# A change to a kernel

A Trainium2 kernel in raw Bass. Each change is traced through the code before it is run; then its result is given, and at the end why.

## The inputs

From the reference program:

~~~python
D_MODEL = 1024
BATCH = 1
SEQ = 512
DEPTH = 1
CONV_CH = D_MODEL
CONV_WIDTH = 31
N_HEADS = 16
HEAD_DIM = 64
ATTN_DIM = N_HEADS * HEAD_DIM
DILATION_GROUPS = ((128, 1), (512, 4), (2048, 16))
ATTN_BLOCK = 128
D_FF = 2816
FFN_CONV_WIDTH = 3
EPS = 1e-6
SPLITS = (2 * CONV_CH, 2 * CONV_CH + ATTN_DIM, 2 * CONV_CH + 2 * ATTN_DIM, 2 * CONV_CH + 3 * ATTN_DIM)
IN_COLS = 2 * CONV_CH + 3 * ATTN_DIM + 2 * D_MODEL
DEPTH_2 = 2
CHUNK = 64
Q_BLOCK = 128
N_MIXERS = 3
HEAD_DIM_2 = D_MODEL // N_HEADS
INNER = N_HEADS * HEAD_DIM_2
IDX_HEADS = 8
IDX_DIM = 64
TOPK_MAX = 256
DIFF_HEADS = N_HEADS // 2
DIFF_DIM = HEAD_DIM_2
ROPE_THETA = 10000.0
LN_EPS = 1e-5
RMS_EPS = 1e-5
ALPHA = (2.0 * DEPTH_2) ** 0.25
BETA = (8.0 * DEPTH_2) ** -0.25
A_IN = 4 * INNER + IDX_HEADS * IDX_DIM + IDX_HEADS + IDX_DIM
B_IN = 4 * INNER
C_IN = 4 * INNER
_drawn_inputs = setup_inputs
def setup_inputs(seed=0):
    out = dict(first_inputs(seed))
    for name, value in second_inputs(seed + 1).items():
        if name != "x":
            out[name + "_2"] = value
    return out
def setup_inputs(seed=0):
    import zlib
    import numpy as np
    out = dict(_drawn_inputs(seed))
    spreads = {}
    factors = {'gate_b': 8.0, 'conv_b': 3.847, 'q_norm_g': 3.914, 'k_norm_g': 3.407, 'ffn_conv_b': 3.867}
    for name, (base, spread) in spreads.items():
        noise = np.random.default_rng([zlib.crc32(name.encode()), seed]).standard_normal(out[name].shape)
        drawn = base * np.exp(spread * noise) if base else spread * noise
        out[name] = __import__('jax').numpy.asarray(drawn.astype(out[name].dtype))
    for name, factor in factors.items():
        out[name] = (out[name] * factor).astype(out[name].dtype)
    return out
~~~

## The kernel

This version passes the check below. Parts that the changes do not touch are left out, as marked.

~~~python
from contextlib import ExitStack
import concourse.bass as bass
import numpy as np
from concourse import mybir
F32 = mybir.dt.float32
F32R = mybir.dt.float32r
ALU = mybir.AluOpType
ACT = mybir.ActivationFunctionType
AX = mybir.AxisListType
P = 128
SEQ = 512
TT = SEQ // P
D = 1024
KT = D // P
HEADS = 16
HD = 64
PAIRS = HEADS // 2
CW = 31
# ... lines 19 to 23 left out
CHUNK = 64
EPS = 1e-6
LN_EPS = 1e-5
ALPHA = 4.0 ** 0.25
SLAB = KT * P
SLOTS = 4
BIG = 1e30
MARK = -3e38
# ... lines 32 to 37 stand in the diff
    ("qk_b", 2), ("v_b", 8), ("stick", 3 * PAIRS - 2), ("out_b", 8),
]
SLAB0, _n = {}, 0
for _name, _count in PHASES:
    SLAB0[_name] = _n
    _n += _count
SLABS = _n
SLAB_END = {name: SLAB0[name] + count for name, count in PHASES}
TILES = [
    ("glu", 16), ("qkv", 20), ("early", 4), ("v_tail", 4), ("conv_out", 8), ("gates", 12), ("attn_out", 8), ("w_out", 8),
    ("up", 2 * FT), ("down", 8), ("idx", 6), ("q2", 8), ("x_idx", 5), ("kv2", 16), ("g2", 8), ("out_a", 8),
    ("qk_b", 2), ("v_b", 8), ("stick", 3 * PAIRS - 2), ("out_b", 8),
]
TILE0, _n = {}, 8
for _name, _count in TILES:
    TILE0[_name] = _n
# ... lines 54 to 67 left out
def quarters(fill, first):
    at, out = 4 * first, {}
    for i, row in enumerate(fill):
# ... lines 71 to 75 left out
B_QUARTERS, B_SLABS = quarters(B_FILL, B_EARLY)
A_GATES = [(0, 0), (1, 4), (0, 1), (0, 2), (1, 5), (0, 3), (0, 4), (1, 6), (0, 5), (0, 6), (1, 7), (0, 7)]
assert A_SLABS == 16 - A_EARLY == len(A_GATES) and B_SLABS == 8
def slabs_done(table, i, q):
    return [n for n, part in table[i, q] if part == 3]
PROB_AT = [0, P, 3 * P, 6 * P]
PT_BLOCKS = 13
# ... lines 83 to 90 stand in the diff
              cos=TT * 32, sin=TT * 32)
SMALL = dict(ln_g=KT, ln_b=KT, g1=KT, gate_b=2 * KT, conv_b=KT, conv_g=KT, qg=1, kg=1, g2=KT, conv_w=KT * CW,
             fw=2 * FT * FCW, fb=2 * FT)
def columns(widths):
    at, out = 0, {}
    for name, w in widths.items():
        out[name] = slice(at, at + w)
        at += w
    return out, at
C_AT, C_W = columns(CONSTS)
S_AT, S_W = columns(SMALL)
def program(nc, x, wstream, consts, small, lnv, out):
    with ExitStack() as ctx:
        def fixed(name, shape, dt=F32):
            return ctx.enter_context(nc.sbuf_tensor(name, shape, dt))
        sems = {}
        def sem(name):
            if name not in sems:
                sems[name] = ctx.enter_context(nc.semaphore(name))
            return sems[name]
        PSUM = ctx.enter_context(nc.psum_tensor("PSUM", [P, 8, SEQ], F32))
        W_HI = fixed("W_HI", [P, SLOTS, SLAB], F32R)
# ... lines 113 to 131 stand in the diff
        with nc.sbuf_tensor("O_HI", [P, TT, D], F32R) as O_HI:
            with nc.sbuf_tensor("O_LO", [P, TT, D], F32R) as O_LO:
                pass
        QKV = tmp("QKV", [P, 3, TT, D])
        with nc.sbuf_tensor("HEAD_BIAS", [P, 2, SEQ], F32) as HEAD_BIAS:
            pass
        with nc.sbuf_tensor("TRIANGLE", [P, 3, P], F32R) as TRIANGLE:
            with nc.sbuf_tensor("REST_EVEN", [P, 2, 3 * P], F32) as REST_EVEN:
                pass
        MASK = tmp("MASK", [P, MB_W])
        conv = scope.enter_context(ExitStack())
# ... lines 143 to 149 stand in the diff
        QK_SQ = conv.enter_context(nc.sbuf_tensor("QK_SQ", [P, 2, D], F32))
        CONV_HI = conv.enter_context(nc.sbuf_tensor("CONV_HI", [P, KT, SEQ], F32R))
        CONV_SQ = CONV_IN[:, :, 0:SEQ]
        conv.close()
        att = scope.enter_context(ExitStack())
        def attention_buffer(name, shape, dt=F32):
            return att.enter_context(nc.sbuf_tensor(name, shape, dt))
# ... lines 157 to 166 left out
        att.close()
        ix = scope.enter_context(ExitStack())
        def index_buffer(name, shape, dt=F32):
            return ix.enter_context(nc.sbuf_tensor(name, shape, dt))
# ... lines 171 to 181 left out
        ix.close()
        stick = scope.enter_context(ExitStack())
        def stick_buffer(name, shape, dt=F32):
            return stick.enter_context(nc.sbuf_tensor(name, shape, dt))
        STICK_QK_HI = stick_buffer("STICK_QK_HI", [P, 2, 2, SEQ], F32R)
        STICK_QK_LO = stick_buffer("STICK_QK_LO", [P, 2, 2, SEQ], F32R)
        STICK_V = stick_buffer("STICK_V", [P, TT, 2, P], F32R)
        STICK_V_PARTS = STICK_V[:, :, :, :].rearrange("p t h (a d) -> p t (h a) d", d=HD)
        STICK_V_HI, STICK_V_LO = STICK_V_PARTS[:, :, 0:4:3, :], STICK_V_PARTS[:, :, 1:3, :]
        LOW_PRODUCTS = stick_buffer("LOW_PRODUCTS", [P, SEQ])
        TAKEN = stick_buffer("TAKEN", [P, 2, 10 * P])
        REST_ODD = stick_buffer("REST_ODD", [P, 2, SEQ])
        with nc.sbuf_tensor("NORM_GAINS", [P, 2, D], F32) as NORM_GAINS:
            pass
        WT_HI = stick_buffer("WT_HI", [P, 2, PT_BLOCKS, P], F32R)
        WT_LO = stick_buffer("WT_LO", [P, 2, PT_BLOCKS, P], F32R)
        norm_stats = stick_buffer("norm_stats", [P, TT, 2, 6])
        mean_var = stick_buffer("mean_var", [P, TT, 2])
        stick.close()
        scope.close()
# ... lines 202 to 209 stand in the diff
        def rest(q):
            return REST_ODD if q % 2 else REST_EVEN
        def wt_block(wt, q):
            return wt[:, 0:2, q:4 * q + 1:3, :]
        def wt_turned(q):
            n = (q + 1) * P
            if q < 2:
# ... lines 217 to 222 left out
        def o_part(k):
            return slice(k * P, (k + 1) * P)
# ... lines 225 to 227 left out
        w_neg, slab_done = sem("w_neg"), sem("slab_done")
        tile_free = sem("tile_free")
        def cst(name):
            return CONST[:, C_AT[name]]
        def sml(name):
            return SMALLS[:, S_AT[name]]
        ident = cst("ident")
        st_q, st_k = qscale[:, 0:1], sml("kg")
# ... lines 236 to 243 left out
        def after(eng, name, count):
            if count > 0:
                eng.wait_ge(sem(name), count)
        def pair_turns(eng, pair):
            for i in range(PAIRS):
                pair(i, i % 2, first=i == 0, last=i == PAIRS - 1)
        block = ctx.enter_context(nc.Block())
        @block.sync
        def _(sp):
            for t in range(TT):
                sp.dma_start(X_TOKENS[:, t, :], x[t * P:(t + 1) * P, :]).then_inc(x_in[t], 16)
            sp.dma_start(CONST[:, :], consts).then_inc(const_in, 16)
            sp.dma_start(SMALLS[:, :], small).then_inc(const_in, 16)
            sp.wait_ge(tile_free, TILE0["attn_out"] + 8)
            sp.dma_start(RESIDUAL, x.rearrange("(t p) d -> p t d", p=P)).then_inc(sem("res_in"), 16)
            for t in range(TT):
                parts = 2 if t == TT - 1 else 1
                for n in range(parts):
                    c = slice(n * D // parts, (n + 1) * D // parts)
                    sp.wait_ge(sem("normed"), TT + t + n + 1)
                    sp.dma_start(out[t * P:(t + 1) * P, c], RESIDUAL[:, t, c]).then_inc(sem("stored"), 16)
            sp.wait_ge(sem("stored"), 16 * (TT + 1))
        @block.gpsimd
        def _(pool):
            def remainder(n):
# ... lines 269 to 276 left out
                pool.dma_start(W_LO[:, r, :], wstream[n], accum_op=ALU.add).then_inc(w_lo_in[r], 16)
            pool.memset(zero[:, :], 0.0).then_inc(sem("filled"), 1)
# ... lines 279 to 286 left out
        def _(pe):
# ... lines 288 to 293 left out
            def transpose_x(name, src, ready):
                for t in range(TT):
                    pe.wait_ge(*ready(t))
# ... lines 297 to 300 left out
            def turn_scaled(scaled, free):
                for c in range(2):
                    if c:
                        pe.wait_ge(tile_free, free)
# ... lines 305 to 313 left out
            def f_phase(name, ready, hi=lambda k: X_HI[:, k, :], lo=lambda k: X_LO[:, k, :], upper=0, wide=False):
                s0, t0 = SLAB0[name], TILE0[name]
                def turn(i, first):
                    for j in range(4):
# ... lines 318 to 320 left out
                        if wide:
                            pe.wait_ge(tile_free, t0 + max(0, 4 * i + j - 7))
                        else:
                            pe.wait_ge(tile_free, t0 - upper if first else t0 + 4 * i + j - 3)
# ... lines 325 to 334 left out
            def t_half(bank, s0, kts, hi, lo, free, ready=None, tokens=None, aside=None, slabs=None):
                pe.wait_ge(tile_free, free)
                banks = bank if isinstance(bank, tuple) else range(bank, bank + TT)
                def products(n, t):
                    s = (s0 + n) % SLOTS
                    for kk in range(2):
                        k = 2 * n + kk
                        if ready and t == 0:
                            ready(k)
                        a, w = slice(t * P, (t + 1) * P), slice(kk * SEQ, (kk + 1) * SEQ)
                        lh, ll = (hi[:, t, o_part(k)], lo[:, t, o_part(k)]) if hi is O_HI else (hi[:, k, a], lo[:, k, a])
                        mm = mm3(PSUM[:, banks[t], :], lh, ll, W_HI[:, s, w], W_LO[:, s, w], k == 0, k == kts - 1)
                    return mm
                def slab(n):
                    s = (s0 + n) % SLOTS
                    slab_ready(s0 + n)
                    for kk in range(2):
                        k = 2 * n + kk
                        if ready:
                            ready(k)
                        for t in range(TT):
                            a, w = slice(t * P, (t + 1) * P), slice(kk * SEQ, (kk + 1) * SEQ)
                            lh, ll = (hi[:, t, o_part(k)], lo[:, t, o_part(k)]) if hi is O_HI else (hi[:, k, a], lo[:, k, a])
                            mm = mm3(PSUM[:, banks[t], :], lh, ll, W_HI[:, s, w], W_LO[:, s, w], k == 0, k == kts - 1)
                    mm.then_inc(slab_done, 1)
                for n in slabs or range(kts // 2 - (2 if tokens else 0)):
                    if aside and n == aside[0]:
                        aside[1]()
                    slab(n)
                if tokens:
                    for t in range(TT):
                        for n in (kts // 2 - 2, kts // 2 - 1):
                            if t == 0:
                                slab_ready(s0 + n)
                            mm = products(n, t)
                            if t == TT - 1:
                                mm.then_inc(slab_done, 1)
                        if t < TT - 1:
                            mm.then_inc(sem(tokens), 1)
            def t_phase(name, ready=None, kts=KT, hi=X_HI, lo=X_LO, first_bank=0, ahead=0, tokens=None, aside=None):
                s0, t0, n = SLAB0[name], TILE0[name], kts // 2
                t_half(first_bank, s0, kts, hi, lo, t0 - ahead, ready)
                t_half(4 - first_bank, s0 + n, kts, hi, lo, t0, tokens=tokens, aside=aside)
            def t_loop(name, turns):
                s0, t0 = SLAB0[name], TILE0[name]
                pe.wait_ge(tile_free, t0)
# ... lines 381 to 383 left out
            def slab_quarter(n, part, s0, bank, free):
                s = (s0 + n) % SLOTS
                if part == 0:
                    slab_ready(s0 + n)
                    pe.wait_ge(tile_free, free)
                for k in range(2 * part, 2 * part + 2):
                    w = slice(k * P, (k + 1) * P)
                    mm = mm3(PSUM[:, bank, :], W_HI[:, s, w], W_LO[:, s, w], X_HI[:, k, :], X_LO[:, k, :],
                             k == 0, k == KT - 1)
                if part == 3:
                    mm.then_inc(slab_done, 1)
            def softmax_attention(a, name, table, early):
                s0, t0 = SLAB0[name], TILE0[name]
                def fill(i, q):
                    for n, part in table[i, q]:
                        slab_quarter(n, part, s0, SLAB_BANK, t0 + (n - 1 if early and n == early else n))
# ... lines 400 to 407 left out
                def scores(i, q):
                    par, n, c = i % 2, (q + 1) * P, slice(q * P, (q + 1) * P)
                    if q == 0:
                        after(pe, f"{a}_qk_lo", 2 * i + 2)
                    after(pe, f"{a}_biased", 2 * (4 * i + q) - 2)
                    for part in range(3):
                        l, r = (QK_LO if part == 2 else QK_HI), (QK_LO if part == 1 else QK_HI)
                        for h in range(2):
                            d = slice(h * HD, (h + 1) * HD)
                            mm = pe.matmul(PSUM[:, SCORE_BANK[q % 2][h], 0:n], l[d, par, 0, c], r[d, par, 1, 0:n],
                                           start=part == 0, stop=part == 2)
                    mm.then_inc(sem(f"{a}_scores"), 1)
# ... lines 420 to 438 left out
                def turn_inverse(i):
                    after(pe, f"{a}_spread", i + 1)
                    after(pe, f"{a}_o", i)
                    if early:
                        pe.wait_ge(tile_free, t0 + early)
# ... lines 444 to 446 left out
                def values(i):
# ... lines 448 to 450 left out
                    for h in range(2):
                        for kb in range(TT):
                            r = slice(4 * kb, 3 * kb + 4)
                            mm = mm3(PSUM[:, OUT_BANK, kb * P:], V_HI[:, kb, h, :], V_LO[:, kb, h, :],
                                     PT_HI[:, h, r, :].rearrange("p b q -> p (b q)"),
                                     PT_LO[:, h, r, :].rearrange("p b q -> p (b q)"),
                                     h == 0 and kb == 0, h == 1 and kb == TT - 1)
                    mm.then_inc(sem(f"{a}_pv"), 1)
                for n in range(early):
                    for part in range(4):
                        slab_quarter(n, part, s0, (SLAB_BANK, OUT_BANK)[n], t0)
# ... lines 462 to 466 left out
                for i in range(PAIRS):
                    scores(i, 0)
                    if i:
                        turn_p(i - 1, 2)
                    fill(i, 0)
                    scores(i, 1)
# ... lines 473 to 475 left out
                    fill(i, 1)
                    scores(i, 2)
                    fill(i, 2)
# ... lines 479 to 482 left out
                    scores(i, 3)
                    turn_p(i, 0)
                    turn_p(i, 1)
                    fill(i, 3)
                turn_p(PAIRS - 1, 2)
                fill(PAIRS, 0)
                turn_p(PAIRS - 1, 3)
                turn_inverse(PAIRS - 1)
                fill(PAIRS, 1)
# ... lines 492 to 500 stand in the diff
                        after(pe, "c_qk_lo", 2 * i + 2)
                    after(pe, "c_taken", 4 * i + q)
                    for part in range(3):
                        l, r = (STICK_QK_LO if part == 2 else STICK_QK_HI), (STICK_QK_LO if part == 1 else STICK_QK_HI)
                        for h in range(2):
                            d = slice(h * HD, (h + 1) * HD)
                            pe.matmul(PSUM[:, STICK_SCORE_BANK[h], 0:n], l[d, par, 0, c], r[d, par, 1, 0:n],
                                      start=part == 0, stop=False, skip_group_check=True)
                    for half in range(2):
                        for h in range(2):
                            d, at = slice(h * HD, (h + 1) * HD), q * P + half * HD
                            mm = pe.matmul(PSUM[:, STICK_SCORE_BANK[h], at:at + HD], TRIANGLE[d, 1 + half, :], TRIANGLE[d, 0, d],
                                           start=False, stop=half == 1, skip_group_check=True)
                    mm.then_inc(sem("c_scores"), 1)
                def turn_w(i, q):
                    after(pe, "c_weights", 4 * i + q + 1)
                    after(pe, "c_wt_lo", 4 * i + (0, 0, 2, 3)[q])
                    for h in range(2):
                        bank, at = (TURN_BANK[q], h * (q + 1) * P) if q < 2 else (TURN_BANK[h], 0)
                        for kb in range(q + 1):
                            k = PROB_AT[q] + kb * P
                            mm = pe.transpose(PSUM[:, bank, at + kb * P:at + (kb + 1) * P], TAKEN[:, h, k:k + P], ident)
                    mm.then_inc(sem("c_wturned"), 1)
# ... lines 524 to 544 stand in the diff
                    if i:
                        turn_w(i - 1, 3)
                    fill(i, 1)
                    scores(i, 2)
                    fill(i, 2)
                    if i:
                        values(i - 1)
                    turn_w(i, 0)
                    turn_w(i, 1)
                    scores(i, 3)
                    fill(i, 3)
                turn_w(PAIRS - 1, 2)
                s0, t0 = SLAB0["out_b"], TILE0["out_b"]
# ... lines 558 to 568 stand in the diff
            f_phase("glu", x_ready("n1"))
            t_loop("qkv", 2)
            t_half(0, SLAB0["qkv"] + 16, KT, X_HI, X_LO, TILE0["qkv"] + 12)
            for n in range(A_EARLY):
                for part in range(4):
                    slab_quarter(n, part, SLAB0["early"], 4 + n, TILE0["early"] - 4)
            pe.wait_ge(tile_free, TILE0["early"])
            pe.wait_ge(sem("conv_sum"), KT - 1)
            pe.matmul(PSUM[:, 0, :], cst("ones"), CONV_SQ[:, 0, :], start=True, stop=True).then_inc(sem("conv_ms"), 1)
            t_half(4, SLAB0["v_tail"], KT, X_HI, X_LO, TILE0["v_tail"])
            f_phase("conv_out", lambda k: pe.wait_ge(sem("conv_lo"), k + 1), lambda k: CONV_HI[:, k, :],
                    lambda k: CONV_LO[:, k, :], upper=4)
            pe.wait_ge(tile_free, TILE0["gates"])
            softmax_attention("a", "gates", A_QUARTERS, 0)
            f_phase("attn_out", lambda k: pe.wait_ge(sem("a_ol"), k + 1), lambda k: O_HI[:, :, o_part(k)],
                    lambda k: O_LO[:, :, o_part(k)], wide=True)
            t_phase("w_out", x_ready("mix"), ahead=4, tokens="w_out_token")
            turn_scaled(TT, TILE0["up"])
            f_phase("up", x_ready("n2"))
            def turn_residual(ks, bank, ready):
                pe.wait_ge(tile_free, ready)
                for t in range(TT):
                    for k in ks:
                        mm = pe.transpose(PSUM[:, bank + k - ks[0], t * P:(t + 1) * P], RESIDUAL[:, t, k * P:(k + 1) * P], ident)
                        if t == TT - 1:
                            mm.then_inc(sem("x_turned"), 1)
            t_phase("down", lambda k: pe.wait_ge(sem("u_lo"), k + 1 + CREDIT), FT, FFN_HI, FFN_LO, first_bank=4,
                    tokens="down_token", aside=(4, lambda: turn_residual(range(0, 4), 4, TILE0["down"] + 4)))
            s0, t0 = SLAB0["idx"], TILE0["idx"]
            t_half(4, s0, KT, X_HI, X_LO, t0 - 4, x_ready("n3", 3),
                   aside=(1, lambda: turn_residual(range(4, 8), 0, TILE0["down"] + 8)))
            s, n = (s0 + 4) % SLOTS, IH + HD
            slab_ready(s0 + 4)
            for k in range(KT):
                w = slice(k * n, (k + 1) * n)
# ... lines 604 to 606 left out
            s0, t0, i0 = SLAB0["q2"], TILE0["q2"], TILE0["idx"]
            t_half(4, s0, KT, X_HI, X_LO, i0 + 4)
            pe.wait_ge(tile_free, i0 + 5)
            for t in range(TT):
                mm = pe.transpose(PSUM[:, 1, t * n:(t + 1) * n], INDEX_KW_T[0:n, t * P:(t + 1) * P],
                                  CONST[0:n, C_AT["ident"].start:C_AT["ident"].start + n])
            mm.then_inc(sem("i_kw"), 1)
            t_half(0, s0 + 4, KT, X_HI, X_LO, t0)
            pe.wait_ge(tile_free, TILE0["x_idx"])
# ... lines 616 to 622 left out
            pe.wait_ge(tile_free, TILE0["x_idx"] + 5)
# ... lines 624 to 632 left out
            t_phase("out_a", lambda k: pe.wait_ge(sem("b_ol"), k + 1), hi=O_HI, lo=O_LO, tokens="out_a_token")
            turn_scaled(2 * TT, TILE0["qk_b"])
            ready = x_ready("n4", 1)
# ... lines 636 to 651 left out
        def _(act):
# ... lines 653 to 658 left out
            def root_mean_squares(src, scratch, nth, ready):
                for t in range(TT):
                    act.wait_ge(*ready(t))
# ... lines 662 to 666 left out
            def load_root_table():
                act.activation(warm[:, :], zero[:, :], ACT.Sqrt).then_inc(sem("warmed"), 1)
            def copy_tokens(name, j0, turns=None, first_bank=0):
                s0 = SLAB0[name]
                turns = turns or PHASE_SLABS[name] // 8
                for i in range(0, turns):
                    for c in range(2):
                        act.wait_ge(slab_done, s0 + 8 * i + 4 * c + 4)
                        for t in range(TT):
                            dst = QKV[:, bass.ds(i + j0, 1), t, c * SEQ:(c + 1) * SEQ]
                            bank = (first_bank + 4 * c) % 8 + t
                            act.activation(dst, PSUM[:, bank:bank + 1, :], ACT.Copy).then_inc(tile_free, 1)
            def attention(a, sq, sk, name, table, early):
# ... lines 680 to 697 left out
                def pt_hi(i, q, h=None):
# ... lines 699 to 706 left out
                    act.activation(dst, src, ACT.Copy).then_inc(sem(f"{a}_pt_hi"), 1)
# ... lines 708 to 713 left out
                def inverse_t(i):
                    after(act, "a_iturned", i + 1)
                    after(act, "a_o", i)
                    act.activation(INVERSE[:, :], PSUM[:, OUT_BANK, :], ACT.Copy).then_inc(sem("a_it"), 1)
                def out_hi(i):
                    after(act, f"{a}_o", i + 1)
                    act.activation(O_HI[:, :, o_part(i)], QKV[:, 1, :, o_part(i)], ACT.Copy).then_inc(sem(f"{a}_oh"), 1)
                def gate(n):
                    act.wait_ge(slab_done, s0 + n + 1)
                    if a == "a":
                        half, tile = A_GATES[n]
                        if half:
                            act.activation(GATE_B[:, tile, :], PSUM[:, SLAB_BANK, :], ACT.Tanh, scale=0.5,
                                           bias=half_gate_b[:, KT + tile:KT + tile + 1]).then_inc(tile_free, 1)
                        else:
                            after(act, "a_gated", tile)
                            act.activation(GATE_TANH[:, 0, :], PSUM[:, SLAB_BANK, :], ACT.Tanh, scale=0.5,
                                           bias=half_gate_b[:, tile:tile + 1]).then_inc(tile_free, 1)
# ... lines 732 to 802 left out
            def negate(n):
                r = n % SLOTS
                act.wait_ge(w_hi_in[r], 16 * (n // SLOTS + 1))
                act.activation(W_LO[:, r, :], W_HI[:, r, :].bitcast(F32), ACT.Copy, scale=-1.0).then_inc(sem("w_neg_act"), 1)
            s0 = SLAB0["glu"]
            for i in range(0, 4):
                for m in range(2):
                    n, tile = s0 + 4 * i + 2 * m, bass.ds(2 * i + m, 1)
                    act.wait_ge(slab_done, n + 1)
                    act.activation(CONV[:, tile, :], PSUM[:, 2 * m:2 * m + 1, :], ACT.Sigmoid).then_inc(tile_free, 1)
# ... lines 813 to 817 left out
            def conv_square(k):
                act.wait_ge(sem("conv_step"), 2 * CW * (k // 2 + 1))
# ... lines 820 to 831 left out
            def conv_silu():
# ... lines 833 to 838 left out
                for k in range(KT):
                    act.wait_ge(sem("conv_silu"), k + 1)
                    act.activation(CONV_HI[:, k, :], CONV[:, k, :], ACT.Copy).then_inc(sem("conv_hi"), 1)
            act.wait_ge(sem("half_bias"), 1)
            for n in range(A_EARLY):
                act.wait_ge(slab_done, SLAB0["early"] + n + 1)
                act.activation(GATE_B[:, n, :], PSUM[:, 4 + n, :], ACT.Tanh, scale=0.5,
                               bias=half_gate_b[:, KT + n:KT + n + 1]).then_inc(tile_free, 1)
            conv_silu()
            act.wait_ge(slab_done, SLAB0["v_tail"] + 4)
            for t in range(TT):
                act.activation(QKV[:, 2, t, SEQ:], PSUM[:, 4 + t, :], ACT.Copy).then_inc(tile_free, 1)
# ... lines 851 to 859 left out
            for k in range(KT):
                act.wait_ge(sem("mixed"), k + 1)
                act.activation(X_HI[:, k, :], GATE_A[:, k, :], ACT.Copy, scale=0.5).then_inc(sem("x_hi"), 1)
# ... lines 863 to 884 left out
            for k in range(KT):
                act.wait_ge(sem("x_turned"), X_TURNS["n3"] + k + 1)
                act.activation(X_HI[:, k, :], PSUM[:, (k + 4) % KT, :], ACT.Copy).then_inc(sem("x_hi"), 1)
            s0 = SLAB0["idx"]
            act.wait_ge(slab_done, s0 + 4)
            for t in range(TT):
                act.activation(INDEX_Q[:, t, :], PSUM[:, 4 + t, :], ACT.Copy).then_inc(tile_free, 1)
            act.wait_ge(slab_done, s0 + 5)
            act.activation(INDEX_KW_T[0:IH + HD, :], PSUM[0:IH + HD, 0, :], ACT.Copy).then_inc(tile_free, 1)
            act.wait_ge(sem("i_kw"), 1)
            act.activation(INDEX_KW[:, :, :], PSUM[:, 1, 0:TT * (IH + HD)].rearrange("p (t n) -> p t n", t=TT),
                           ACT.Copy).then_inc(tile_free, 1)
            copy_tokens("q2", 0, first_bank=4)
            for k in range(TT + 1):
                act.wait_ge(sem("i_turned"), k + 1)
                dst = INDEX_Q_T[:, k, :] if k < TT else INDEX_K_T[:, :]
                act.activation(dst, PSUM[:, k, :], ACT.Copy).then_inc(tile_free, 1)
# ... lines 902 to 919 left out
            def stick_qk_hi(i, j, slab, bank):
                act.wait_ge(slab_done, slab + 1)
                after(act, "c_scores", 4 * i - 4)
                act.activation(STICK_QK_HI[:, i % 2, j, :], PSUM[:, bank, :], ACT.Copy, scale=(HD ** -0.5, 1.0)[j])\
                    .then_inc(sem("c_qk_hi"), 1)
            for j in range(2):
                stick_qk_hi(0, j, SLAB0["qk_b"] + j, j)
            act.wait_ge(tile_free, TILE0["v_b"])
            copy_tokens("v_b", 2, first_bank=4)
            s0 = SLAB0["stick"]
            def taken(i, q):
# ... lines 931 to 934 left out
                act.activation(rest(q)[:, :, 0:n], z, ACT.Sigmoid, scale=-1.0).then_inc(sem("c_left"), 1)
                after(act, "c_wturned", u - 3)
                act.activation(TAKEN[:, :, at:at + n], z, ACT.Sigmoid).then_inc(sem("c_taken"), 1)
            def wt_hi(i, q):
                after(act, "c_wturned", 4 * i + q + 1)
                after(act, "c_pv", i)
                act.activation(wt_block(WT_HI, q), wt_turned(q), ACT.Copy).then_inc(sem("c_wt_hi"), 1)
            def stick_v_hi(i):
                after(act, "c_pv", i)
                act.activation(STICK_V_HI, QKV[:, 2, :, o_part(i)].rearrange("p t (h d) -> p t h d", d=HD), ACT.Copy)\
                    .then_inc(sem("c_v_hi"), 1)
            def low_products(i):
                after(act, "c_pv", i + 1)
# ... lines 948 to 954 stand in the diff
            def slabs(i, q):
                for n in slabs_done(STICK_QUARTERS, i, q):
                    pair, kind = (n // 3, n % 3) if n < 3 * PAIRS - 3 else (PAIRS - 1, 2)
                    if kind < 2:
                        stick_qk_hi(pair + 1, kind, s0 + n, STICK_SLAB_BANK[n % 2])
                    else:
                        act.wait_ge(slab_done, s0 + n + 1)
# ... lines 962 to 973 stand in the diff
                slabs(i, 1)
                taken(i, 2)
                slabs(i, 2)
                if i:
                    low_products(i - 1)
                wt_hi(i, 0)
                wt_hi(i, 1)
# ... lines 981 to 983 left out
                slabs(i, 3)
# ... lines 985 to 991 left out
        def _(dve):
            def lo_x(name, scale):
                for k in range(KT):
                    dve.wait_ge(sem("x_hi"), X0[name] + k + 1)
                    dve.scalar_tensor_tensor(X_LO[:, k, :], PSUM[:, k, :],
                                             scale[:, k:k + 1] if scale is not None else 1.0,
                                             X_HI[:, k, :].bitcast(F32), ALU.mult, ALU.subtract)\
# ... lines 999 to 1002 left out
            def rms_scale(src, dst, nth, t):
                dve.wait_ge(sem("root"), TT * nth + t + 1)
                dve.reciprocal(row_ms[:, 4 + t:5 + t], row_ms[:, 4 + t:5 + t]).then_inc(sem("inv_root"), 1)
                dve.wait_ge(sem("inv_root"), TT * nth + t + 1)
                dve.tensor_scalar(dst[:, t, :], src[:, t, :], row_ms[:, 4 + t:5 + t], None, ALU.mult)\
# ... lines 1008 to 1014 left out
            def add_residual(name, c, t, first_bank=0):
# ... lines 1016 to 1018 left out
                dve.tensor_tensor(r, PSUM[:, bank, :], r, ALU.add).then_inc(tile_free, 1)
            def attention(a, sq, sk, bias, name, table, early):
                t0 = TILE0[name]
                def head_bias(i):
                    after(dve, "a_biased", 8 * i)
                    for h in range(2):
                        dve.scalar_tensor_tensor(HEAD_BIAS[:, h, :], cst("dist"), cst("slopes")[:, 2 * i + h:2 * i + h + 1],
                                                 cst("nlnw"), ALU.mult, ALU.add).then_inc(sem("a_hb"), 1)
                def qk_lo(i):
                    for j, s in enumerate((sq, sk)):
                        after(dve, f"{a}_qk_hi", 2 * i + j + 1)
                        dve.scalar_tensor_tensor(QK_LO[:, i % 2, j, :], PSUM[:, TURN_BANK[j], :], s,
                                                 QK_HI[:, i % 2, j, :].bitcast(F32),
                                                 ALU.mult, ALU.subtract).then_inc(sem(f"{a}_qk_lo"), 1)
# ... lines 1033 to 1065 left out
                def gate(n):
                    if a == "a":
# ... lines 1068 to 1070 left out
                        dve.wait_ge(tile_free, t0 + n + 1)
                        g = GATE_A[:, tile, :]
                        dve.scalar_tensor_tensor(g, GATE_TANH[:, 0, :], 1.0, g, ALU.add, ALU.mult).then_inc(sem("a_gated"), 1)
# ... lines 1074 to 1083 left out
                def inverse_gate(i):
                    after(dve, "b_iturned", i + 1)
                    after(dve, "b_gated", i + 1)
                    dve.tensor_tensor(INVERSE[:, :], PSUM[:, OUT_BANK, :], GATE_A[:, i, :], ALU.mult).then_inc(sem("b_it"), 1)
                def output(i):
                    after(dve, f"{a}_pv", i + 1)
                    after(dve, f"{a}_it", i + 1)
                    dve.scalar_tensor_tensor(QKV[:, 1, :, o_part(i)], PSUM[:, OUT_BANK, :].rearrange("p (t q) -> p t q", q=P),
                                             0.5 if a == "b" else 1.0, INVERSE[:, :].rearrange("p (t q) -> p t q", q=P),
                                             ALU.mult, ALU.mult).then_inc(sem(f"{a}_o"), 1)
# ... lines 1094 to 1149 left out
            def rope(src, heads, cos, sin, n):
# ... lines 1151 to 1160 left out
                dve.tensor_tensor(a, v, c, ALU.mult).then_inc(step, 1)
                dve.tensor_tensor(b, v, s, ALU.mult).then_inc(step, 1)
# ... lines 1163 to 1165 left out
            def layer_part(name, nth, c, t):
# ... lines 1167 to 1169 left out
                dve.scalar_tensor_tensor(r, r, ALPHA, PSUM[:, bank, :], ALU.mult, ALU.add).then_inc(tile_free, 1)
                dve.wait_ge(tile_free, f0 + 4 * c + t + 1)
                dve.bn_stats(norm_stats[:, t, c, :], r).then_inc(sem("stats"), 1)
            def layer_variance(nth, t):
# ... lines 1174 to 1176 left out
                dve.tensor_scalar(mean_var[:, t, 1:2], mean_var[:, t, 1:2], LN_EPS, None, ALU.add).then_inc(sem("variance"), 1)
# ... lines 1178 to 1194 left out
            dve.memset(eps[:, :], EPS).then_inc(sem("filled"), 1)
            dve.memset(CONV_IN[:, :, 0:CW - 1], 0.0).then_inc(sem("padded"), 1)
# ... lines 1197 to 1199 left out
            dve.tensor_scalar(half_gate_b[:, :], sml("gate_b"), 0.5, None, ALU.mult).then_inc(sem("half_bias"), 1)
# ... lines 1201 to 1208 left out
            for i in range(0, KT // 2):
                dve.wait_ge(tile_free, TILE0["glu"] + 4 * i + 4)
                for m in range(2):
                    v, g = CONV_IN[:, bass.ds(2 * i + m, 1), CW - 1:], CONV[:, bass.ds(2 * i + m, 1), :]
                    dve.tensor_tensor(v, v, g, ALU.mult).then_inc(sem("glu_mul"), 1)
                for tap in range(CW):
                    for m in range(2):
# ... lines 1216 to 1218 left out
                        if tap == 0:
                            b = SMALLS[:, bass.ds(2 * i + (S_AT["conv_b"].start + m), 1)]
                            dve.wait_ge(sem("glu_mul"), 2 * i + m + 1)
                            dve.tensor_scalar(acc, src, w, b, ALU.mult, ALU.add).then_inc(step, 1)
                        else:
                            dve.wait_ge(step, 2 * CW * i + 2 * tap + m - 1)
                            dve.scalar_tensor_tensor(acc, src, w, acc, ALU.mult, ALU.add).then_inc(step, 1)
# ... lines 1226 to 1228 left out
            def head_squares(j, tiles=range(TT)):
                dve.wait_ge(tile_free, TILE0["qkv"] + 8 * j + 8)
                for t in tiles:
# ... lines 1232 to 1237 left out
                    dve.tensor_reduce(head_ms[:, n, :], QK_SQ[:, n % 2, :].rearrange("p (h e) -> p h e", e=HD),
                                      AX.X, ALU.add).then_inc(sem("q_ss"), 1)
# ... lines 1240 to 1246 left out
            for k in range(KT):
                dve.tensor_tensor(CONV[:, k, :], CONV[:, k, :], CONV_ROOT[:, 1, :], ALU.mult).then_inc(sem("conv_scaled"), 1)
# ... lines 1249 to 1257 left out
            dve.tensor_scalar(st_q, sml("qg"), -(HD ** -0.5), None, ALU.mult).then_inc(sem("q_inv"), 1)
# ... lines 1259 to 1261 left out
            for j in range(2):
                for t in range(TT):
                    v = QKV[:, j, t, :].rearrange("p (h e) -> p h e", e=HD)
                    dve.tensor_tensor(v, v, dup(head_ms[:, j * TT + t, :], HD), ALU.mult).then_inc(sem("q_normal"), 1)
# ... lines 1266 to 1272 left out
            for k in range(KT):
# ... lines 1274 to 1278 left out
                dve.tensor_tensor(g, g, GATE_B[:, k, :], ALU.add).then_inc(sem("mixed"), 1)
# ... lines 1280 to 1327 left out
            dve.wait_ge(tile_free, TILE0["idx"] + 4)
            for t in range(TT):
                rope(INDEX_Q[:, t, :], IH, trig("cos", t), trig("sin", t), t).then_inc(sem("rope_step"), 1)
            dve.wait_ge(tile_free, TILE0["idx"] + 6)
# ... lines 1332 to 1340 left out
            dve.tensor_scalar(INDEX_W[:, :, :], INDEX_KW[:, :, 0:IH], IH ** -0.5, None, ALU.mult).then_inc(sem("i_w"), 1)
            dve.memset(MASK[:, :], 0.0).then_inc(sem("i_w"), 1)
            dve.wait_ge(sem("i_w"), 2)
            for qb in range(1, 4):
                a = MB_AT[qb] + qb * P
                dve.tensor_scalar(MASK[:, a:a + P], cst("chunk"), -1.0, None, ALU.mult).then_inc(sem("i_w"), 1)
            dve.wait_ge(sem("i_w"), 5)
            give(dve, "i_acc")
            for u in range(3 * IH):
# ... lines 1350 to 1353 left out
                dve.scalar_tensor_tensor(acc, INDEX_RELU[:, u % 4, 0:(qb + 1) * P], INDEX_W[:, qb, h:h + 1], acc, ALU.mult,
                                         ALU.add).then_inc(sem("i_acc"), 1)
# ... lines 1356 to 1369 left out
            dve.tensor_scalar(MASK[:, :], MASK[:, :], MARK, BIG, ALU.not_equal, ALU.mult).then_inc(sem("masked"), 1)
            dve.wait_ge(tile_free, TILE0["kv2"] + 8)
# ... lines 1372 to 1380 left out
            def scaled(t):
                inverse_deviation(1, t)
                dve.tensor_scalar(X_TOKENS[:, t, :], RESIDUAL[:, t, :], mean_var[:, t, 0:1], mean_var[:, t, 1:2],
                                  ALU.subtract, ALU.mult).then_inc(sem("x_scaled"), 1)
# ... lines 1385 to 1399 left out
            def stick_qk_lo(i, j, bank):
                after(dve, "c_qk_hi", 2 * i + j + 1)
                dve.scalar_tensor_tensor(STICK_QK_LO[:, i % 2, j, :], PSUM[:, bank, :], (HD ** -0.5, 1.0)[j],
                                         STICK_QK_HI[:, i % 2, j, :].bitcast(F32), ALU.mult, ALU.subtract)\
                    .then_inc(sem("c_qk_lo"), 1)
                after(dve, "c_qk_lo", 2 * i + j + 1)
                dve.sem_inc(tile_free, 1)
            for j in range(2):
                stick_qk_lo(0, j, j)
            dve.tensor_copy(TRIANGLE[:, 0, :], ident).then_inc(sem("c_tables"), 1)
            dve.tensor_copy(TRIANGLE[:, 1:3, :], cst("nbig").rearrange("p (h q) -> p h q", h=2)).then_inc(sem("c_tables"), 1)
            def weights(i, q):
# ... lines 1412 to 1414 left out
                for h in range(2):
                    dve.tensor_tensor_scan(r[:, h, n - 1::-1], r[:, h, n - 1::-1], zero[:, 0:1].to_broadcast([P, n]), 1.0,
                                           ALU.mult, ALU.add).then_inc(sem("c_rest"), 1)
# ... lines 1418 to 1420 left out
                dve.tensor_tensor(w, w, r[:, :, 1:n], ALU.mult).then_inc(sem("c_weights"), 1)
            def wt_lo(i, q):
                after(dve, "c_wt_hi", 4 * i + q + 1)
                dve.tensor_tensor(wt_block(WT_LO, q), wt_turned(q), wt_block(WT_HI, q).bitcast(F32), ALU.subtract)\
                    .then_inc(sem("c_wt_lo"), 1)
            def stick_v_lo(i):
                after(dve, "c_v_hi", i + 1)
                dve.tensor_tensor(STICK_V_LO, QKV[:, 2, :, o_part(i)].rearrange("p t (h d) -> p t h d", d=HD),
                                  STICK_V_HI.bitcast(F32), ALU.subtract).then_inc(sem("c_v_lo"), 1)
            def slabs(i, q):
                for n in slabs_done(STICK_QUARTERS, i, q):
                    pair, kind = (n // 3, n % 3) if n < 3 * PAIRS - 3 else (PAIRS - 1, 2)
                    if kind < 2:
                        stick_qk_lo(pair + 1, kind, STICK_SLAB_BANK[n % 2])
                    else:
                        after(dve, "c_gate", pair + 1)
                        g = GATE_A[:, pair, :]
                        dve.tensor_tensor(g, PSUM[:, STICK_SLAB_BANK[n % 2], :], g, ALU.mult).then_inc(sem("c_gated"), 1)
                        after(dve, "c_gated", pair + 1)
                        dve.sem_inc(tile_free, 1)
            def stick_output(i):
# ... lines 1442 to 1448 stand in the diff
                dve.tensor_tensor(QKV[:, 1, :, o_part(i)], LOW_PRODUCTS[:, :].rearrange("p (t q) -> p t q", q=P),
                                  GATE_A[:, i, :].rearrange("p (t q) -> p t q", q=P), ALU.mult).then_inc(sem("c_o"), 1)
            def stick_out_lo(i):
# ... lines 1452 to 1466 stand in the diff
                slabs(i, 2)
                if i:
                    stick_output(i - 1)
                wt_lo(i, 0)
                wt_lo(i, 1)
                weights(i, 3)
                if i:
                    stick_out_lo(i - 1)
                slabs(i, 3)
            stick_v_lo(PAIRS - 1)
# ... lines 1477 to 1480 left out
            for t in range(TT):
                layer_part("out_b", 2, 0, t)
            for t in range(TT):
                layer_part("out_b", 2, 1, t)
# ... lines 1485 to 1513 left out
def weight_stream(i):
# ... lines 1515 to 1518 left out
    stick = np.stack([q[1:], k[1:], g[:-1]], axis=1).reshape(-1, P, SLAB)
# ... lines 1520 to 1560 left out
~~~

## The check

Each version is built for the chip and then run in the instruction-level simulator with its race detector on. The run must end, and the outputs must be finite and agree with the reference within bounds. A version can fail by a data race, a semaphore race, a deadlock, NaN or inf, wrong values, a read of memory that it has not written, or a refusal by the build. The simulator fills memory that was never written with NaN and refuses most reads of bytes that still belong to an earlier tile.

## Change 1, to the kernel above

~~~diff
--- before.py
+++ after.py
@@ -32,6 +32,7 @@
 CREDIT = 8
 SCORE_BANK, TURN_BANK, SLAB_BANK, OUT_BANK = ((0, 1), (2, 3)), (4, 5), 6, 7
 CONV_STEPS = KT * CW
+AREA = 29984
 PHASES = [
     ("glu", 2 * KT), ("qkv", 20), ("early", 4), ("v_tail", 4), ("conv_out", 8), ("gates", 12), ("attn_out", 8), ("w_out", 8),
     ("up", 2 * FT), ("down", FT), ("idx", 5), ("q2", 8), ("kv2", 16), ("g2", 8), ("out_a", 8),
@@ -83,8 +84,10 @@
 MB_AT = {1: 0, 2: 256, 3: 640}
 MB_W = 1152
 STICK_SCORE_BANK, STICK_OUT_BANK, STICK_SLAB_BANK = (0, 1), (2, 3), (6, 7)
-OUT_B_BANKS = (0, 1, 6, 7), (2, 3, 4, 5)
-STICK_FILL = 6 * [[4, 4, 0, 4]] + [[4, 4, 0, 0], [4, 2, 0, 2]]
+OUT_B_BANKS = (0, 1, 2, 3), (4, 5, 6, 7)
+def stick_out_bank(i):
+    return STICK_OUT_BANK if i < PAIRS - 1 else STICK_SLAB_BANK
+STICK_FILL = [[4, 2, 2, 4]] + 5 * [[4, 4, 0, 4]] + [[4, 4, 0, 2], [2, 2, 0, 2]]
 STICK_QUARTERS, STICK_SLABS = quarters(STICK_FILL, 0)
 assert STICK_SLABS == 3 * PAIRS - 2
 CONSTS = dict(ident=P, ones=P, dist=SEQ, nlnw=SEQ, slopes=HEADS, chunk=P, nbig=2 * P,
@@ -113,19 +116,6 @@
         W_LO = fixed("W_LO", [P, SLOTS, SLAB], F32R)
         X_HI = fixed("X_HI", [P, KT, SEQ], F32R)
         X_LO = fixed("X_LO", [P, KT, SEQ], F32R)
-        GATE_A = fixed("GATE_A", [P, KT, SEQ])
-        GATE_B = fixed("GATE_B", [P, KT, SEQ])
-        CONST = fixed("CONST", [P, C_W])
-        SMALLS = fixed("SMALLS", [P, S_W])
-        zero = fixed("zero", [P, 1])
-        eps = fixed("eps", [P, 1])
-        warm = fixed("warm", [P, 1])
-        half_gate_b = fixed("half_gate_b", [P, 2 * KT])
-        row_ms = fixed("row_sums", [P, 2 * TT])
-        qscale = fixed("qscale", [P, 1])
-        X_SCALED = GATE_B[:, :, :].rearrange("p k s -> p (k s)").rearrange("p (t d) -> p t d", t=TT)
-        RESIDUAL = GATE_B[:, :, :].rearrange("p k s -> p (k s)").rearrange("p (t d) -> p t d", t=TT)
-        X_TOKENS = GATE_A[:, :, :].rearrange("p k s -> p (k s)").rearrange("p (t d) -> p t d", t=TT)
         scope = ExitStack()
         def tmp(name, shape, dt=F32):
             return scope.enter_context(nc.sbuf_tensor(name, shape, dt))
@@ -143,7 +133,7 @@
         with nc.sbuf_tensor("CONV_IN", [P, KT, SEQ + CW - 1], F32) as CONV_IN:
             pass
         CONV_LO = conv.enter_context(nc.sbuf_tensor("CONV_LO", [P, KT, SEQ], F32R))
-        conv.enter_context(nc.sbuf_tensor("pad", [P, KT, CW - 1], F32))
+        conv.enter_context(nc.sbuf_tensor("pad", [P, KT, CW + 1], F32))
         CONV = conv.enter_context(nc.sbuf_tensor("CONV", [P, KT, SEQ], F32))
         CONV_ROOT = conv.enter_context(nc.sbuf_tensor("CONV_ROOT", [P, 2, SEQ], F32))
         head_ms = conv.enter_context(nc.sbuf_tensor("head_ms", [P, 2 * TT, HEADS], F32))
@@ -202,8 +192,22 @@
         ffn = ExitStack()
         FFN_HI = ffn.enter_context(nc.sbuf_tensor("FFN_HI", [P, FT, SEQ], F32R))
         FFN_LO = ffn.enter_context(nc.sbuf_tensor("FFN_LO", [P, FT, SEQ], F32R))
+        ffn.close()
+        fixed("AREA", [P, AREA])
+        GATE_A = fixed("GATE_A", [P, KT, SEQ])
+        GATE_B = fixed("GATE_B", [P, KT, SEQ])
+        CONST = fixed("CONST", [P, C_W])
+        SMALLS = fixed("SMALLS", [P, S_W])
+        zero = fixed("zero", [P, 1])
+        eps = fixed("eps", [P, 1])
+        warm = fixed("warm", [P, 1])
+        half_gate_b = fixed("half_gate_b", [P, 2 * KT])
+        row_ms = fixed("row_sums", [P, 2 * TT])
+        qscale = fixed("qscale", [P, 1])
+        X_SCALED = GATE_B[:, :, :].rearrange("p k s -> p (k s)").rearrange("p (t d) -> p t d", t=TT)
+        RESIDUAL = GATE_B[:, :, :].rearrange("p k s -> p (k s)").rearrange("p (t d) -> p t d", t=TT)
+        X_TOKENS = GATE_A[:, :, :].rearrange("p k s -> p (k s)").rearrange("p (t d) -> p t d", t=TT)
         FFN_CONV = GATE_A[:, 0:4, :]
-        ffn.close()
         O_T = QKV[:, 0, :, :].rearrange("p t d -> p (t d)").rearrange("p (k s) -> p k s", k=KT)
         def x_tile(buf, k):
             return buf[:, k, :].rearrange("p (t q) -> p t q", q=P)
@@ -492,9 +496,9 @@
                 values(PAIRS - 1)
             def stick_attention():
                 s0, t0 = SLAB0["stick"], TILE0["stick"]
-                def fill(i, q):
-                    for n, part in STICK_QUARTERS[i, q]:
-                        slab_quarter(n, part, s0, STICK_SLAB_BANK[n % 2], t0 + max(n - 1, 0))
+                def fill(i, q, some=slice(None)):
+                    for n, part in STICK_QUARTERS[i, q][some]:
+                        slab_quarter(n, part, s0, STICK_SLAB_BANK[n % 2], t0 + n - 1 if n else t0 - 4)
                 def scores(i, q):
                     par, n, c = i % 2, (q + 1) * P, slice(q * P, (q + 1) * P)
                     if q == 0:
@@ -524,21 +528,24 @@
                 def values(i):
                     after(pe, "c_wt_lo", 4 * i + 4)
                     after(pe, "c_v_lo", i + 1)
-                    after(pe, "c_o", i)
+                    after(pe, "c_add", 2 * i)
+                    if i == PAIRS - 1:
+                        pe.wait_ge(tile_free, TILE0["out_b"])
                     for h in range(2):
                         for kb in range(TT):
                             r = slice(4 * kb, 3 * kb + 4)
                             for part in (WT_HI, WT_LO):
-                                mm = pe.matmul(PSUM[:, STICK_OUT_BANK[h], kb * P:], STICK_V[:, kb, h, :],
+                                mm = pe.matmul(PSUM[:, stick_out_bank(i)[h], kb * P:], STICK_V[:, kb, h, :],
                                                part[:, h, r, :].rearrange("p b q -> p (b q)"),
                                                start=kb == 0 and part is WT_HI, stop=kb == TT - 1 and part is WT_LO)
                     mm.then_inc(sem("c_pv"), 1)
-                pe.wait_ge(tile_free, t0 - 4)
-                fill(0, 0)
+                fill(0, 0, slice(2))
                 pe.wait_ge(tile_free, t0)
+                scores(0, 0)
+                fill(0, 0, slice(2, None))
                 for i in range(PAIRS):
-                    scores(i, 0)
                     if i:
+                        scores(i, 0)
                         turn_w(i - 1, 2)
                         fill(i, 0)
                     scores(i, 1)
@@ -558,11 +565,15 @@
                 def ready(k):
                     pe.wait_ge(sem("c_ol"), k + 1)
                 pe.wait_ge(sem("c_taken"), 4 * PAIRS)
-                t_half(OUT_B_BANKS[0], s0, KT, O_HI, O_LO, t0, ready, slabs=(0,))
+                pe.wait_ge(sem("c_add"), 2 * PAIRS - 2)
+                free = TILE0["stick"]
+                t_half(OUT_B_BANKS[0], s0, KT, O_HI, O_LO, free, ready, slabs=(0,))
                 turn_w(PAIRS - 1, 3)
-                t_half(OUT_B_BANKS[0], s0, KT, O_HI, O_LO, t0, ready, slabs=(1,))
+                t_half(OUT_B_BANKS[0], s0, KT, O_HI, O_LO, free, ready, slabs=(1,))
                 values(PAIRS - 1)
-                t_half(OUT_B_BANKS[0], s0, KT, O_HI, O_LO, t0, ready, slabs=(2, 3))
+                t_half(OUT_B_BANKS[0], s0, KT, O_HI, O_LO, free, ready, slabs=(2, 3))
+                pe.wait_ge(sem("c_add"), 2 * PAIRS)
+                pe.wait_ge(sem("c_wt_lo"), 4 * PAIRS)
                 t_half(OUT_B_BANKS[1], s0 + KT // 2, KT, O_HI, O_LO, t0, tokens="out_b_token")
             pe.wait_ge(const_in, 32)
             transpose_x("n1", X_SCALED, lambda t: (sem("x_scaled"), t + 1))
@@ -948,7 +959,7 @@
                 after(act, "c_o", i)
                 for h in range(2):
                     d, other = slice(h * HD, (h + 1) * HD), slice((1 - h) * HD, (2 - h) * HD)
-                    act.activation(LOW_PRODUCTS[d, :], PSUM[other, STICK_OUT_BANK[h], :], ACT.Copy).then_inc(sem("c_low"), 1)
+                    act.activation(LOW_PRODUCTS[d, :], PSUM[other, stick_out_bank(i)[h], :], ACT.Copy).then_inc(sem("c_low"), 1)
             def stick_out_hi(i):
                 after(act, "c_o", i + 1)
                 act.activation(O_HI[:, :, o_part(i)], QKV[:, 1, :, o_part(i)], ACT.Copy).then_inc(sem("c_oh"), 1)
@@ -962,12 +973,11 @@
                         act.activation(GATE_A[:, pair, :], PSUM[:, STICK_SLAB_BANK[n % 2], :], ACT.Sigmoid)\
                             .then_inc(sem("c_gate"), 1)
             act.wait_ge(sem("normed"), TT)
-            slabs(0, 0)
             for i in range(PAIRS):
                 taken(i, 0)
                 if i:
                     wt_hi(i - 1, 2)
-                    slabs(i, 0)
+                slabs(i, 0)
                 taken(i, 1)
                 if i:
                     wt_hi(i - 1, 3)
@@ -1442,7 +1452,7 @@
                 for h in range(2):
                     d = slice(h * HD, (h + 1) * HD)
                     after(dve, "c_low", 2 * i + h + 1)
-                    dve.tensor_tensor(LOW_PRODUCTS[d, :], PSUM[d, STICK_OUT_BANK[h], :], LOW_PRODUCTS[d, :], ALU.add)\
+                    dve.tensor_tensor(LOW_PRODUCTS[d, :], PSUM[d, stick_out_bank(i)[h], :], LOW_PRODUCTS[d, :], ALU.add)\
                         .then_inc(sem("c_add"), 1)
                 after(dve, "c_add", 2 * i + 2)
                 after(dve, "c_gated", i + 1)
@@ -1452,15 +1462,15 @@
                 after(dve, "c_oh", i + 1)
                 dve.tensor_tensor(O_LO[:, :, o_part(i)], QKV[:, 1, :, o_part(i)], O_HI[:, :, o_part(i)].bitcast(F32),
                                   ALU.subtract).then_inc(sem("c_ol"), 1)
-            slabs(0, 0)
             for i in range(PAIRS):
                 weights(i, 0)
                 if i:
                     wt_lo(i - 1, 2)
-                    slabs(i, 0)
+                slabs(i, 0)
+                if i:
+                    stick_v_lo(i - 1)
                 weights(i, 1)
                 if i:
-                    stick_v_lo(i - 1)
                     wt_lo(i - 1, 3)
                 slabs(i, 1)
                 weights(i, 2)
~~~

### Trace

1. The diff, hunk by hunk.
- `AREA = 29984` is new.
- `OUT_B_BANKS` becomes (0,1,2,3),(4,5,6,7). `stick_out_bank(i)` gives banks (2,3) for pairs 0 to 6 and (6,7) for pair 7. `STICK_FILL` is redistributed.
- Ten fixed buffers and three views move below the scratch scope, behind a reserved tensor `AREA`. `pad` grows from 30 to 32 columns per row. `ffn.close()` moves up.
- PE: `fill` takes a slice, slab 0 waits `t0 - 4`, `values` waits `c_add` instead of `c_o`, `scores(0, 0)` moves inside slab 0, and out_b gets new waits.
- ScalarE and VectorE: the output bank is chosen by pair, `slabs(0, 0)` follows the first `taken`/`weights`, and `stick_v_lo(i - 1)` precedes `weights(i, 1)`.

2. Does `AREA` cover the scratch buffers? It holds 29984*4 = 119936 bytes.
- Shared part: QKV 49152 + MASK 4608 = 53760. The nested aliases fit inside: HEAD_BIAS is 4096, and TRIANGLE 1536 + REST_EVEN 3072 is 4608.
- Conv: 16384 + 1024 + 16384 + 4096 + 512 + 8192 + 16384 = 62976, which ends at 116736.
- Stick: 8192 + 8192 + 4096 + 2048 + 10240 + 4096 + 13312 + 13312 + 192 + 32 = 63712, which ends at 117472.
- FFN: 2*45056 = 90112.
- All three lie under 119936. The attention and index declarations are left out. Attention has 66176 bytes available. Guessed from uses, QK 16384, V 8192, PT 26624, probabilities 10240, and two 2048 tiles come to 65536, which leaves 640 for statistics. The visible uses are consistent with the constant, but the unseen lines are not proved.

3. Does the total fit?
- W and X: 65536. AREA: 119936. Gates: 32768.
- CONST is 128+128+512+512+16+128+256+128+128 = 1936 columns. SMALLS is 490 columns. Together they take 9704 bytes. The small ones add 12 + 64 + 32 + 4 = 112.
- The sum is 228056, against 224 KiB = 229376, so 1320 remain. The Trainium skill's SBUF page puts the usable size nearer 208 KiB after descriptor scratch. The passing layout already needed 65536 + 42584 + 117472 = 225592, so that reserve is not the bound applied to this build. If attention was the old peak at 119936, the total is unchanged.

4. Does any moved name get used too early? `X_SCALED`, `RESIDUAL`, `X_TOKENS` and `FFN_CONV` are all defined after the `GATE_A`/`GATE_B` declarations. Their writers are unchanged. CONV_IN needs 8*542*4 = 17344, and CONV_LO + pad is 17408, so CONV still starts beyond it. The 64-byte shift moves CONV to CONV_HI against the attention buffers. Their declarations are left out, so that overlap stays a small doubt.

5. `STICK_FILL` by hand.
- Row sums are 12, 5*12, 10, 6: 88 quarters = 22 slabs, and the assert holds.
- Row 0: slab 0 in q0, slab 1 halves in q1 and q2, slab 2 in q3.
- Row 3: slabs 9, 10, 11 in q0, q1, q3.
- Row 6: 18, 19, then half of 20. Row 7: the rest of 20 in q0, 21 in q1 and q3.
- Slab 19 (k of pair 7) finishes in row 6, before `scores(7, 0)`. Slab 20 (gate of pair 6) is drained at (7,0), before `stick_output(6)`, which waits `c_gated` 7 after `slabs(7, 2)`.

6. Is slab 0 in bank 6 early? It waits `t0 - 4` = v_b + 4. `copy_tokens("v_b", 2, first_bank=4)` drains banks 4 to 7 first and 0 to 3 second, so bank 6 is empty at that count. Slab 1 (bank 7) waits t0. Slab 2 (bank 6) waits t0+1, slab 0 drained. Slab 20 waits t0+19, slab 18 drained. Slab 21 waits t0+20, slab 19 drained. VectorE makes these increments in slab order, so each count has one meaning.

7. `scores(0, 0)` writes banks 0 and 1 after `pe.wait_ge(tile_free, t0)`, when the second v_b half is copied out. It waits `c_qk_lo` 2. The list slices give parts 0,1 and then 2,3, so `slab_done` still rises once. Any wait on `c_tables` is not printed; the move adds no order change against lines before `stick_attention`.

8. Deadlock at the start? PE runs half of slab 0, scores, the rest of slab 0, then `scores(0, 1)`, which waits `c_taken` 1. ScalarE runs `taken(0, 0)` first and then `slabs(0, 0)`. VectorE runs `weights(0, 0)` and then drains slab 0. Slab 2 needs t0+1, available by then. Had ScalarE kept `slabs` first it would also have worked; the new order matches PE. Slab 1 ends in `fill(0, 2)` and is drained by `slabs(0, 2)` on both engines. Slab 3 waits t0+2, satisfied there.

9. `stick_v_lo(i - 1)` earlier: it waits `c_v_hi` i. ScalarE's printed part of iteration i, up to `wt_hi(i, 1)`, holds no `stick_v_hi`, so pair i-1's call must be in the left-out part of the preceding iteration for the old order `v_lo` → `values(i - 1)` → `low_products(i - 1)` to run. No cycle appears. Overwriting STICK_V_LO stays behind `c_pv` through `stick_v_hi`'s wait.

10. `values(i)` with `after(pe, "c_add", 2 * i)`: for i = 3 the count is 6, so both adds of pair 2 have read banks 2 and 3. Each add waits `c_low`, so ScalarE's reads are over too. Beyond the adds, `c_o` covers only the multiply from LOW_PRODUCTS and GATE_A into QKV, and `low_products` still waits it itself.

11. Pair 7 writes banks 6 and 7. Slab 21 used bank 7. `pe.wait_ge(tile_free, TILE0["out_b"])` is t0+22, reached when VectorE's `slabs(7, 3)` has finished its gate multiply. That comes at the end of the loop's work and before the tail, and it does not wait on `values(7)`. ScalarE and VectorE both read through `stick_out_bank(7)`.

12. The out_b first half writes 0 to 3. `c_taken` 32 closes banks 0 and 1. `c_add` 14 closes 2 and 3 for pair 6, and it comes from `stick_output(6)` inside iteration 7. `turn_w(7, 3)` uses 4 and 5, disjoint. `ready(k)` for slabs 0 and 1 needs `c_ol` up to 4; k = 7 is needed only after `values(7)`.

13. The second half writes 4 to 7. `c_wt_lo` 32 closes the turn banks, since `wt_lo` waits `wt_hi`. `c_add` 16 closes banks 6 and 7. The reader's bank expression in `layer_part` is left out; the new table equals 4c+t, so both `OUT_B_BANKS[c][t]` and plain indexing agree. VectorE reads 0 to 3 while PE writes 4 to 7, which the PSUM page's bank rule permits.

14. Weighing: no fault is found in the printed lines. The riskiest new access is `values(7)` into banks 6 and 7, closed by the wait on `TILE0["out_b"]`, with its readers closed by `c_add` 16. The remaining doubts are the unseen attention sizes against `AREA` and the unseen limit. The forecast is a pass.

Verdict before the run: it passes the check (chance of passing: 87 in 100).

### Result

The version passed the check. It also gave the right result on a Trainium2 chip.

## Why change 1 passed

A near version failed with a data race:

~~~text
PsumBankConflict: PSUM bank conflict (core 0): Activation READ(PSUM) and the earlier PE WRITE(PSUM) both use PSUM bank 0, partitions 0-31, and nothing orders them: the earlier instruction is PE instruction #6290 and engine Activation is only synchronized with PE instructions through #6281.
Prior Instruction I-8511 :  PE Matmult out=[dt.float32@PSUM_set+64:[[4096, 128], [1, 64]]] in=[dt.float32r@TRIANGLE_set:[[384, 64], [1, 64]], dt.float32r@TRIANGLE_set+256:[[384, 64], [1, 128]]] start_tensor_calc=False stop_tensor_calc=True tile_size=(64, 128) tile_position=(0, 0) 
[cut]
~~~

From that version to this one (the hunks that bear on the fault; 5 others are left out):

~~~diff
--- before.py
+++ after.py
@@ -86,6 +86,4 @@
 STICK_SCORE_BANK, STICK_OUT_BANK, STICK_SLAB_BANK = (0, 1), (2, 3), (6, 7)
 OUT_B_BANKS = (0, 1, 2, 3), (4, 5, 6, 7)
-def stick_slab_bank(n):
-    return STICK_SLAB_BANK[n % 2] if n else STICK_OUT_BANK[0]
 def stick_out_bank(i):
     return STICK_OUT_BANK if i < PAIRS - 1 else STICK_SLAB_BANK
@@ -541,10 +540,13 @@
                                                start=kb == 0 and part is WT_HI, stop=kb == TT - 1 and part is WT_LO)
                     mm.then_inc(sem("c_pv"), 1)
-                pe.wait_ge(tile_free, t0 - 4)
+                fill(0, 0, slice(2))
+                pe.wait_ge(tile_free, t0)
+                scores(0, 0)
+                fill(0, 0, slice(2, None))
                 for i in range(PAIRS):
-                    scores(i, 0)
                     if i:
+                        scores(i, 0)
                         turn_w(i - 1, 2)
-                    fill(i, 0)
+                        fill(i, 0)
                     scores(i, 1)
                     if i:
~~~

The easiest break is at the start of `stick_attention`. `copy_tokens("v_b", 2, first_bank=4)` copies banks 4 to 7 out first, then 0 to 3. So a PE wait of `t0 - 4` covers only banks 4 to 7, while `t0` covers all eight.

This version starts `fill(0, 0, slice(2))` in bank 6 under `t0 - 4`. It then issues `pe.wait_ge(tile_free, t0)` before `scores(0, 0)` writes banks 0 and 1.

The near version had `pe.wait_ge(tile_free, t0 - 4)` and then `scores(0, 0)` directly. Its other waits, `c_qk_lo` 2 and `c_taken` 0, say nothing of the v_b copies. The message names a PE matmul from `TRIANGLE` into bank 0 at offset 64, which is `half` 1, `h` 0. It is the ninth matmul of `scores(0, 0)`, and #6281 plus nine is #6290. The Activation instruction is not printed; it is likely the v_b copy of bank 0. The near version also put slab 0 in bank 2, which `t0 - 4` does not free either; the wait that its `fill` used for slab 0 is not printed, so whether that was a second conflict is open.

The deciding rule is in the message and on the PSUM page: two engines on one bank and quadrant must be ordered.

At the end, `pe.wait_ge(tile_free, TILE0["out_b"])` frees banks 6 and 7 for pair 7.

The trace in hindsight. The forecast was right. Step 7 decided it: the wait on `t0` stands before `scores(0, 0)`. Step 6 supplied the reason that slab 0 may start earlier, in bank 6. Step 2 guessed the attention sizes, step 4 left their overlap with the conv buffers open, step 9 inferred where `stick_v_hi` is called, and step 13 did not see the reader's bank expression. The pass settles for the checker that `AREA` and the 228056 bytes were accepted and that none of these doubts became a fault. The chip run gave the right result as well.

To carry over. When PE work is moved ahead of a wait on a shared drain counter, list which banks that count has freed, in the order in which the draining engine copies them, and match each bank the moved matmuls write to it.
